# A change to a kernel

A Trainium2 kernel in Tile. Each change is traced through the code before it is run; then its result is given, and at the end why.

## The inputs

From the reference program:

~~~python
D_MODEL = 1024
BATCH = 1
SEQ = 256
DEPTH = 2
HEAD_DIM = 64
HEADS_A = 8
HEADS_B = 8
HEADS_C = 8
WIDTH = HEADS_A * HEAD_DIM
N_BRANCH = 3
ROPE_DIM = HEAD_DIM // 4
ROPE_THETA = 500000.0
MOBA_BLOCK = 256
MOBA_TOPK = 3
MOBA_Q_CHUNK = 32
IDX_HEADS = 8
IDX_DIM = 64
DSA_TOPK_MAX = 256
Q_BLOCK = 128
RMS_EPS = 1e-6
SECTION_SIZES = (
    WIDTH, WIDTH, WIDTH, WIDTH,
    WIDTH, WIDTH, WIDTH, WIDTH,
    WIDTH, WIDTH, WIDTH, WIDTH,
    IDX_HEADS * IDX_DIM, IDX_DIM, IDX_HEADS,
    HEADS_C,
    N_BRANCH * D_MODEL,
)
D_IN = sum(SECTION_SIZES)
SPLIT_POINTS = tuple(int(v) for v in np.cumsum(SECTION_SIZES)[:-1])
GRID_W = 64
CTX_LEN = 256
N_FOURIER_GROUPS = 4
FOURIER_GROUP_DIM = D_MODEL // 8
FOURIER_WIDTH = N_FOURIER_GROUPS * FOURIER_GROUP_DIM
N_SGU_HEADS = 4
SGU_HEAD_DIM = D_MODEL // 8
SGU_WIDTH = N_SGU_HEADS * SGU_HEAD_DIM
CHUNK = 128
EVEN_IN_WIDTH = FOURIER_WIDTH + 2 * SGU_WIDTH
EVEN_OUT_WIDTH = FOURIER_WIDTH + SGU_WIDTH
NA_HEADS = 16
def setup_inputs(seed=0):
    out = dict(first_inputs(seed))
    for name, value in second_inputs(seed + 1).items():
        if name != "x":
            out[name + "_2"] = value
    return out
def setup_inputs(seed=0):
    import zlib
    import numpy as np
    out = dict(_drawn_inputs(seed))
    spreads = {}
    factors = {'norm_gain': 3.842,
     'even_b_s_2': 3.418,
     'odd_q_g_2': 8.0,
     'odd_k_g_2': 8.0,
     'odd_rpb_2': 38.052,
     'ffn_conv_b_2': 8.0}
    for name, (base, spread) in spreads.items():
        noise = np.random.default_rng([zlib.crc32(name.encode()), seed]).standard_normal(out[name].shape)
        drawn = base * np.exp(spread * noise) if base else spread * noise
        out[name] = __import__('jax').numpy.asarray(drawn.astype(out[name].dtype))
    for name, factor in factors.items():
        out[name] = (out[name] * factor).astype(out[name].dtype)
    return out
~~~

## The kernel

This version passes the check below. Parts that the changes do not touch are left out, as marked.

~~~python
from contextlib import ExitStack
import numpy as np
import concourse.bass as bass
import concourse.tile as tile
from concourse import mybir
from concourse._compat import with_exitstack
F32 = mybir.dt.float32
F32R = mybir.dt.float32r
I32 = mybir.dt.int32
BF16 = mybir.dt.bfloat16
AF = mybir.ActivationFunctionType
ALU = mybir.AluOpType
AX = mybir.AxisListType
PSUM = bass.MemoryType.PSUM
P = 128
D = 1024
S = 256
KD = D // P
# ... lines 19 to 23 left out
EPS = 1e-6
# ... lines 25 to 66 left out
for _n, _w in (
    ("ng0", 8), ("ng1", 8), ("n1g0", 8), ("n1g1", 8), ("n2g0", 8), ("n2g1", 8),
# ... lines 69 to 75 left out
def tile_model(ctx: ExitStack, tc: tile.TileContext, A: dict, out: bass.AP, dbg=None):
    nc = tc.nc
    PE, ACT, DVE, POOL, SP = nc.tensor, nc.scalar, nc.vector, nc.gpsimd, nc.sync
    cp = ctx.enter_context(tc.tile_pool(name="cp", bufs=1))
    wp = ctx.enter_context(tc.tile_pool(name="wp", bufs=1))
    sp = ctx.enter_context(tc.tile_pool(name="sp", bufs=1))
    dp = ctx.enter_context(tc.tile_pool(name="dp", bufs=1, space=bass.MemoryType.DRAM))
    pm = ctx.enter_context(tc.tile_pool(name="pm", bufs=1, space=PSUM))
    px = ctx.enter_context(tc.tile_pool(name="px", bufs=1, space=PSUM))
    turn = [0]
    def ps_mm(name):
        if turn[0] is not None:
            turn[0] += 1
            if turn[0] % 4 == 0:
                return px.tile([P, 512], F32, tag="x", bufs=1, name=name)
        return pm.tile([P, 512], F32, tag="mm", bufs=3, name=name)
    def ps_at(name):
        return pm.tile([P, 512], F32, tag="at", bufs=2, name=name)
    def ps_tr(name):
        return pm.tile([P, 512], F32, tag="tr", bufs=2, name=name)
# ... lines 96 to 106 stand in the diff
    def C2(t, name, a=0, b=None):
        o, w = _C[name]
        return t[:, o - _C1 + a:o - _C1 + (w if b is None else b)]
    def V(name, a=0, b=None):
        o, w = _V[name]
        return vec[:, o + a:o + (w if b is None else b)]
    cs = cp.tile([P, 16], F32, name="cs")
    ident = C("ident")
    uid = [0]
    def nm(s):
        uid[0] += 1
        return f"{s}{uid[0]}"
    barrier = []
# ... lines 120 to 127 left out
    def piece(src):
        _, nk, cn = src.shape
        pool, nr, nw = rings[npiece[0] % len(rings)]
        npiece[0] += 1
        raw = pool.tile([P, nk, cn], F32, tag="raw", bufs=nr, name=nm("raw"))
        SP.dma_start(raw, src)
        hi = pool.tile([P, nk, cn], F32R, tag="whi", bufs=nw, name=nm("whi"))
        lo = pool.tile([P, nk, cn], F32R, tag="wlo", bufs=nw, name=nm("wlo"))
        behind(ACT.activation(hi, raw, AF.Copy))
        behind(DVE.tensor_sub(lo, raw, hi.bitcast(F32)))
        return hi, lo, nk
    filler = [None]
    owed = [0]
    def fill(n=1):
        owed[0] = owed[0] + n if filler[0] is not None else 0
# ... lines 143 to 145 left out
        for _ in range(n):
# ... lines 147 to 149 left out
    def load_ahead(key, src, n=4):
        p = ahead.setdefault(key, [])
        while len(p) < n:
            k = 2 * len(p)
            p.append(piece(src[:, k:k + 2, :]))
    def chunk(src, step=2, key=None):
        kt = src.shape[1]
        p = ahead.pop(key, [])
        return p + [piece(src[:, k:min(k + step, kt), :]) for k in range(step * len(p), kt, step)]
    pending = []
    def later(fn):
        pending.append(fn)
# ... lines 162 to 165 left out
    def mm_group(pieces, targets):
        n = len(pending)
        kt = sum(n for _, _, n in pieces)
        k0 = 0
        for hi, lo, nk in pieces:
            for t in targets:
                for i in range(nk):
                    t(k0 + i, hi[:, i, :], lo[:, i, :], k0 + i == 0, k0 + i == kt - 1)
            k0 += nk
        flush(n)
    def tok_target(ps, xh, xl, tsl):
        def step(k, hi, lo, first, last):
            PE.matmul(ps, xh[:, k, tsl], hi, start=first, stop=False)
            PE.matmul(ps, xh[:, k, tsl], lo, start=False, stop=False)
            PE.matmul(ps, xl[:, k, tsl], hi, start=False, stop=last)
        return step
    def feat_target(ps, m, xh, xl):
        msl = slice(m * P, (m + 1) * P)
        def step(k, hi, lo, first, last):
            PE.matmul(ps, hi[:, msl], xh[:, k, :], start=first, stop=False)
            PE.matmul(ps, hi[:, msl], xl[:, k, :], start=False, stop=False)
            PE.matmul(ps, lo[:, msl], xh[:, k, :], start=False, stop=last)
        return step
    def mm_feat4(name, pieces, xh, xl):
        pss = [ps_mm(nm(name)) for _ in range(2)]
        for c in range(2):
            sl = slice(c * S, c * S + S)
            mm_group(pieces, [feat_target(pss[b][:, sl], 2 * b + c, xh, xl) for b in range(2)])
        return pss
    def keep_up(ps, n, w):
        for _ in range(n):
            PE.matmul(ps[:, 0:256], w[:, 0:P], w[:, 256:512], start=True, stop=True)
    def mm_row(name, pieces, xh, xl, tsl, use):
        ps = ps_mm(nm(name))
        mm_group(pieces, [tok_target(ps, xh, xl, tsl)])
# ... lines 201 to 206 stand in the diff
        i = sp.tile([P, n], I32, tag="rni", bufs=2, name=nm("rsi"))
        y = sp.tile([P, n], F32, tag="rny", bufs=4, name=nm("rsy"))
        t = sp.tile([P, n], F32, tag="rnt", bufs=2, name=nm("rst"))
        DVE.tensor_scalar(i, v.bitcast(I32), 1, None, op0=ALU.arith_shift_right)
        DVE.tensor_scalar(y.bitcast(I32), i, -1.0, float(0x5F3759DF), op0=ALU.mult, op1=ALU.add)
        for _ in range(3):
            DVE.tensor_mul(t, y, y)
            DVE.scalar_tensor_tensor(t, t, -0.5, v, op0=ALU.mult, op1=ALU.mult)
            DVE.scalar_tensor_tensor(y, t, 1.5, y, op0=ALU.add, op1=ALU.mult)
        return y
    class Row:
        def __init__(self, ap, junk="jx", table=True):
            self.ap, self.junk, self.table = ap, junk, table
        def square(self, a, w=512):
            if a == 0:
                self.ss = sp.tile([P, 4], F32, tag="rss", bufs=8, name=nm("rss"))
                self.u = sp.tile([P, 1], F32, tag="rsu", bufs=8, name=nm("rsu"))
            s_ = self.last = self.ss[:, a // 256:a // 256 + 1]
            junk = sp.tile([P, 512], BF16, tag=self.junk, bufs=1, name=nm("junk"))
            ACT.activation(junk[:, :w], self.ap[:, a:a + w], AF.Square, accum_out=s_)
            if a == 0:
                DVE.tensor_scalar(self.u, s_, 1.0 / D, EPS, op0=ALU.mult, op1=ALU.add)
                if not self.table:
                    return
                w_ = sp.tile([P, 1], F32, tag="rsr", bufs=8, name=nm("rsr"))
                ACT.activation(w_, self.u, AF.Sqrt)
            elif a + w < D:
                DVE.scalar_tensor_tensor(self.u, s_, 1.0 / D, self.u, op0=ALU.mult, op1=ALU.add)
        def rstd(self):
            v = sp.tile([P, 1], F32, tag="rsv", bufs=8, name=nm("rsv"))
            if not self.table:
                DVE.scalar_tensor_tensor(v, self.last, 1.0 / D, self.u, op0=ALU.mult, op1=ALU.add)
                return rsqrt(v, 1)
            r = sp.tile([P, 1], F32, tag="rsr", bufs=8, name=nm("rsr"))
            y = sp.tile([P, 1], F32, tag="rsy", bufs=8, name=nm("rsy"))
            t = sp.tile([P, 1], F32, tag="rst", bufs=8, name=nm("rst"))
            ACT.activation(r, self.last, AF.Sqrt, scale=1.0 / D, bias=self.u)
            DVE.scalar_tensor_tensor(v, self.last, 1.0 / D, self.u, op0=ALU.mult, op1=ALU.add)
            DVE.tensor_scalar_mul(v, v, -0.5)
            DVE.reciprocal(y, r)
            DVE.scalar_tensor_tensor(t, y, v, y, op0=ALU.mult, op1=ALU.mult)
            DVE.scalar_tensor_tensor(y, t, 1.5, y, op0=ALU.add, op1=ALU.mult)
            return y
        def scaled(self):
            y = self.rstd()
            xs = sp.tile([P, D], F32, tag="big", bufs=2, name=nm("xs"))
            DVE.tensor_scalar_mul(xs, self.ap, y)
            return xs
# ... lines 255 to 264 stand in the diff
                    k = 4 * g + i
                    PE.transpose(ps[:, i * P:(i + 1) * P], xs[:, k * P:(k + 1) * P], ident)
                for i in range(4):
                    k = 4 * g + i
                    src, ga = ps[:, i * P:(i + 1) * P], gains[:, k:k + 1]
                    if i == 3 or even and i == 1:
                        if shifts is None:
                            ins = DVE.tensor_scalar_mul(f[:, i, :], src, ga)
                        else:
                            ins = DVE.tensor_scalar(f[:, i, :], src, ga, shifts[:, k:k + 1], op0=ALU.mult, op1=ALU.add)
                    elif shifts is None:
                        ins = ACT.activation(f[:, i, :], src, AF.Copy, scale=ga)
                    else:
                        ins = ACT.activation(f[:, i, :], src, AF.Identity, scale=ga, bias=shifts[:, k:k + 1])
                    yield ins
                hd = hh[:, 4 * g:4 * g + 4, o:o + P]
                a = ACT.activation(hd, f, AF.Copy)
                yield a
                d = DVE.tensor_sub(hl[:, 4 * g:4 * g + 4, o:o + P], f, hd.bitcast(F32))
                yield d
            if last:
                barrier[:] = [a.ins, d.ins]
    def split_to(hi, lo, src):
        ACT.activation(hi, src, AF.Copy)
        DVE.tensor_sub(lo, src, hi.bitcast(F32))
    modd = dp.tile([2, 2, 6 * D], F32, name="modd")
    ada_pool = [None]
    def ada(tasks):
        tiles = [(layer, g, k) for layer, g in tasks for k in range(KD)]
        raws, biases = {}, {}
        def load(i):
            if i >= len(tiles):
                return
            layer, g, k = tiles[i]
            raws[i] = ada_pool[0].tile([P, 1024], F32, tag="adaw", bufs=2, name=nm("adaw"))
            SP.dma_start(raws[i], A["ada_w"][layer, g, :, k, :])
        def reduce(layer, g, acc, n):
            ps = ps_tr(nm("pada"))
# ... lines 303 to 306 left out
            r = sp.tile([P, 2, 256], F32, tag="t512", bufs=4, name=nm("adar"))[:, 0:n, :]
# ... lines 308 to 310 left out
            for j in range(4):
                o = g * 1024 + j * 256
                SP.dma_start(modd[layer:layer + 1, 0:n, o:o + 256], r[32 * j:32 * j + 1])
# ... lines 314 to 316 left out
        for i, (layer, g, k) in enumerate(tiles):
            rows_ = range(2 if layer == 0 or g < 2 else 1)
            n = len(rows_)
            if k == 0:
                if i:
                    reduce(*done_)
                acc = ada_pool[0].tile([P, 2, D], F32, tag="adaa", bufs=1, name=nm("adaa"))
                bias = biases[layer, g] = ada_pool[0].tile([P, 256], F32, tag="adab", bufs=1, name=nm("adab"))
                for j in range(4):
                    o = g * 1024 + j * 256
                    SP.dma_start(bias[32 * j:32 * j + 32, :], A["ada_b"][layer:layer + 1, o:o + 256].broadcast_to([32, 256]))
            raw = raws.pop(i)
            for s in rows_:
                c = cs[:, 2 * k + s:2 * k + s + 1]
                if k == 0:
                    behind(DVE.tensor_scalar_mul(acc[:, s, :], raw, c))
                else:
                    behind(DVE.scalar_tensor_tensor(acc[:, s, :], raw, c, acc[:, s, :], op0=ALU.mult, op1=ALU.add))
            load(i + 2)
            done_ = layer, g, acc, n
            yield 1
        reduce(*done_)
    def block1(pa):
        scope = ExitStack()
        pt = scope.enter_context(tc.tile_pool(name="pt", bufs=1, reuse_waits="tile", side="right"))
        fb = pa.tile([P, 2, 8], F32, name="fb")
        one = pa.tile([P, 1], F32, name="one")
        DVE.memset(one, 1.0)
        def rope(q3, t):
            h = q3.shape[1]
            tmp = pt.tile([P, 8, 16], F32, tag="rope", bufs=1, name=nm("rope"))[:, :h, :]
            cos = C("cos", t * 16, t * 16 + 16).unsqueeze(1).broadcast_to([P, h, 16])
            sin = C("sin", t * 16, t * 16 + 16).unsqueeze(1).broadcast_to([P, h, 16])
            DVE.tensor_mul(tmp[:, :, 0:8], q3[:, :, 8:16], sin[:, :, 0:8])
# ... lines 351 to 373 stand in the diff
                        for h in range(4):
                            PE.transpose(ps2[:, h * P:(h + 1) * P], qs[:, h * P:(h + 1) * P], ident)
                        DVE.tensor_copy(dst[:, :, tok(t)], ps2.rearrange("p (h t) -> p h t", h=4))
                    later(turn_)
                fill()
            def plain_T(pieces, scale, dst):
# ... lines 380 to 391 stand in the diff
                g = pt.tile([P, 4, S], F32, tag="g", bufs=2, name=nm("g"))
                for m, ps in zip((0, 2), mm_feat4("pg", pieces, hh, hl)):
                    th = sp.tile([P, 512], F32, tag="t512", bufs=4, name=nm("th"))
                    ACT.activation(th, ps, AF.Tanh, scale=0.5)
                    DVE.scalar_tensor_tensor(g[:, m:m + 2, :].rearrange("p a t -> p (a t)"), th, 1.0, ps,
                                             op0=ALU.add, op1=ALU.mult)
                fill()
                return g
            def attend(qT, kT, v, g, mask0, mask1, oh, ol, between, terms=None):
                def scores(hp):
                    mx = pt.tile([P, 4], F32, tag="mx", bufs=3, name=nm("mx"))
                    sm_ = pt.tile([P, 4], F32, tag="sum", bufs=3, name=nm("sum"))
                    pss = [ps_at(nm("psc")) for j in range(2)]
                    for qs_, ks_, o_, n in ((slice(0, 128), slice(0, 128), 0, 128),
                                            (slice(128, 256), slice(0, 256), 128, 256)):
                        if terms is not None:
                            for j in range(2):
                                o = 64 * j + 32 * (hp % 2)
                                PE.matmul(pss[j][:, o_:o_ + 256], terms[0][o:o + 4, hp // 2, qs_],
                                          terms[1][o:o + 4, hp // 2, :], start=True, stop=False, tile_position=(o, 0))
                        for j in range(2):
                            PE.matmul(pss[j][:, o_:o_ + n], qT[64 * j:64 * j + 64, hp, qs_],
                                      kT[64 * j:64 * j + 64, hp, ks_], start=terms is None, stop=True)
                    pr = []
                    for j in range(2):
                        ps = pss[j]
                        s_ = pt.tile([P, 384], F32, tag="s", bufs=3, name=nm("s"))
                        DVE.tensor_tensor_reduce(s_[:, 0:128], ps[:, 0:128], mask0, -1.0, BIG, ALU.add, ALU.min,
                                                 mx[:, 2 * j:2 * j + 1])
                        DVE.tensor_tensor_reduce(s_[:, 128:384], ps[:, 128:384], mask1, -1.0, BIG, ALU.add, ALU.min,
                                                 mx[:, 2 * j + 1:2 * j + 2])
                        for q, sl in ((0, slice(0, 128)), (1, slice(128, 384))):
                            ACT.activation(s_[:, sl], s_[:, sl], AF.Exp, scale=-1.0,
                                           bias=mx[:, 2 * j + q:2 * j + q + 1],
                                           accum_out=sm_[:, 2 * j + q:2 * j + q + 1])
                        pr.append(s_)
# ... lines 428 to 432 left out
                def mix(hp, pr):
                    pT = []
                    for j in range(2):
                        ps = ps_tr(nm("ppT"))
                        for b in range(3):
                            PE.transpose(ps[:, b * P:(b + 1) * P], pr[j][:, b * P:(b + 1) * P], ident)
                        t_ = pt.tile([P, 384], F32, tag="pT", bufs=3, name=nm("pT"))
                        ACT.activation(t_, ps[:, :384], AF.Copy)
                        pT.append(t_)
                    return pT
                def values_(hp, pT):
                    po = ps_tr(nm("po"))
                    for j in range(2):
                        h = 2 * hp + j
                        PE.matmul(po[64 * j:64 * j + 64, 0:256], v[:, 0, h * 64:h * 64 + 64], pT[j][:, 0:256],
                                  start=True, stop=False)
                    for j in range(2):
                        h = 2 * hp + j
                        PE.matmul(po[64 * j:64 * j + 64, 128:256], v[:, 1, h * 64:h * 64 + 64], pT[j][:, 256:384],
                                  start=False, stop=True)
                    o = pt.tile([P, S], F32, tag="t256", bufs=3, name=nm("o"))
                    DVE.tensor_mul(o, po[:, :S], g[:, hp, :])
                    split_to(oh[:, hp, :], ol[:, hp, :], o)
                pr = None
                for i in range(5):
                    nxt = scores(i) if i < 4 else None
                    pT = mix(i - 1, pr) if i else None
                    if between:
                        between.pop(0)()
                    if i == 4:
                        later(lambda: values_(3, pT))
                    elif i:
                        values_(i - 1, pT)
                    pr = nxt
            qki = pa.tile([P, 8, S], F32, tag="qk", bufs=3, name=nm("qki"))
            qi, ki = qki[:, 0:4, :], qki[:, 4, :]
# ... lines 469 to 482 stand in the diff
            lf = pt.tile([P, 2, 8], F32, tag="lf", name=nm("lf"))
            az = pt.tile([P, 2, 8], F32, tag="az", name=nm("az"))
            DVE.tensor_tensor(z, sm[:, :, 72:80], fb[:, l, :].unsqueeze(1).broadcast_to([P, 2, 8]), op=ALU.add)
            DVE.tensor_scalar_min(lf, z, 0.0)
            DVE.scalar_tensor_tensor(az, lf, -2.0, z, op0=ALU.mult, op1=ALU.add)
            ACT.activation(az, az, AF.Exp, scale=-1.0)
            ACT.activation(az, az, AF.Ln, bias=one)
            DVE.tensor_sub(lf, lf, az)
            cumT = [pt.tile([P, 2, S], F32R, tag=f"cumT{i}", name=nm("cumT")) for i in range(2)]
            sel = []
            def forget():
                ps = ps_tr(nm("pcum"))
                PE.matmul(ps[:, 0:8], C("tri"), lf[:, 0, :], start=True, stop=True)
                PE.matmul(ps[:, 8:16], C("ones"), lf[:, 0, :], start=True, stop=False)
                PE.matmul(ps[:, 8:16], C("tri"), lf[:, 1, :], start=False, stop=True)
                cum = pt.tile([P, 2, 8], F32, tag="cum", name=nm("cum"))
                DVE.tensor_copy(cum, ps[:, 0:16])
                part = pt.tile([P, 2, 2, 8], F32R, tag="cumr", name=nm("cumr"))
                split_to(part[:, 0], part[:, 1], cum)
                part = part.bitcast(F32)
                for i in range(2):
                    z = sp.tile([P, 2, 8, 32], F32, tag="t512", bufs=4, name=nm("cumz"))
                    POOL.memset(z, 0.0)
                    POOL.memset(z[:, :, :, 2 - 2 * i:4 - 2 * i], 1.0)
                    for j in range(2):
                        for h in range(2):
                            DVE.tensor_scalar_mul(
                                z.rearrange("p t (g h x) r -> p t g h x r", g=2, h=2)[:, :, :, h, :, 2 * i + j],
                                part[:, j].rearrange("p t (g x h) -> p t g x h", g=2, h=2)[:, :, :, :, h],
                                1.0 - 2.0 * i)
                    ps = ps_tr(nm("pcz"))
                    for g in range(2):
                        for t in range(2):
                            PE.transpose(ps[:, (2 * g + t) * P:(2 * g + t + 1) * P],
                                         z[:, t, 4 * g:4 * g + 4, :].rearrange("p h r -> p (h r)"), ident)
                    ACT.activation(cumT[i].rearrange("p g t -> p (g t)"), ps, AF.Copy)
# ... lines 519 to 530 left out
            def select_(t):
                n = (t + 1) * P
                cm = C("m0") if t == 0 else C("m1")
                acc = pt.tile([P, n], F32, tag=f"acc{t}", name=nm("acc"))
                DVE.memset(acc, 0.0)
                per = 512 // n
                for h0 in range(0, 8, 2 * per):
                    pss = [ps_at(nm("pix")) for j in range(2)]
                    rs = []
                    for i in range(per):
                        for j in range(2):
                            hs = slice(64 * j, 64 * j + 64)
                            PE.matmul(pss[j][:, i * n:i * n + n], qi[hs, h0 // 2 + i, tok(t)], ki[hs, :n],
                                      start=True, stop=True)
                    for j in range(2):
                        r = sp.tile([P, 512], F32, tag="t512", bufs=4, name=nm("r"))
                        ACT.activation(r, pss[j], AF.Relu)
                        rs.append(r)
                    for i in range(per):
                        for j in range(2):
                            h = h0 + 2 * i + j
                            DVE.scalar_tensor_tensor(acc, rs[j][:, i * n:i * n + n], wi[:, t, h:h + 1], acc,
                                                     op0=ALU.mult, op1=ALU.add)
                DVE.tensor_add(acc, acc, cm)
                yield
                cur, rest = acc, pt.tile([P, S], F32, tag="wk", bufs=1, name=nm("wk"))[:, :n]
                for r in range(8):
                    m8 = pt.tile([P, 8], F32, tag="m8", bufs=2, name=nm("m8"))
                    DVE.max(m8, cur)
                    DVE.match_replace(rest, m8, cur, -BIG)
                    cur = rest
                    if r % 2:
                        yield
                DVE.tensor_tensor(acc, cur, acc, op=ALU.is_equal)
                DVE.scalar_tensor_tensor(acc, acc, NEG, cm, op0=ALU.mult, op1=ALU.min)
                sel.append(acc)
            def project(b):
                r = {}
                qk = pa.tile([P, 8, S], F32, tag="qk", bufs=3, name=nm("qk"))
# ... lines 570 to 580 stand in the diff
                r["qT"], r["kT"] = qT, kT
                return r, [lambda: heads(0, 0.125, qT), lambda: heads(1, 1.0, kT), v_, g_]
            outs = []
            mac = pa.tile([P, KD, S], F32, tag="mac", name=nm("mac"))
            merged = []
            def merge(n):
                ths = []
                def gate_(c2):
                    if n == 2 and c2 == 0:
                        merged.extend(pa.tile([P, KD, S], F32R, tag="qk", bufs=3, name=nm("mh")) for _ in range(2))
                    pcs = chunk(W[13 + 2 * n + c2])
                    ths.clear()
                    for ps in mm_feat4("pmg", pcs, hh, hl):
                        th = pa.tile([P, 512], F32, tag="mth", bufs=2, name=nm("mth"))
                        ACT.activation(th, ps, AF.Tanh, scale=0.5)
                        ths.append(th)
                    fill()
                def branch_(c2):
                    pcs = chunk(A["w_branch"][l, n, c2])
                    for m, ps in zip((0, 2), mm_feat4("py", pcs, outs[n][0], outs[n][1])):
                        k = c2 * 4 + m
                        th = ths[m // 2]
                        mk = mac[:, k:k + 2, :].rearrange("p a t -> p (a t)")
                        if n == 0:
                            DVE.scalar_tensor_tensor(mk, th, 1.0, ps, op0=ALU.add, op1=ALU.mult)
                        else:
                            DVE.scalar_tensor_tensor(th, th, 1.0, ps, op0=ALU.add, op1=ALU.mult)
                            DVE.tensor_add(mk, mk, th)
                        if n == 2:
                            split_to(merged[0][:, k:k + 2, :].rearrange("p a t -> p (a t)"),
# ... lines 611 to 613 left out
            def branch(b, r, between):
                oh = pa.tile([P, 4, S], F32R, tag="oh", bufs=2, name=nm("oh"))
                ol = pa.tile([P, 4, S], F32R, tag="ol", bufs=2, name=nm("ol"))
                m0, m1 = (sel[0], sel[1]) if b == 1 else (C("m0"), C("m1"))
                attend(r["qT"], r["kT"], r["v"], r["g"], m0, m1, oh, ol, between, cumT if b == 2 else None)
                outs.append((oh, ol))
                if dbg is not None and l == 0:
                    for hp in range(4):
                        o = pt.tile([P, S], F32, tag="t256", bufs=3, name=nm("dbgo"))
                        DVE.tensor_add(o, oh[:, hp, :].bitcast(F32), ol[:, hp, :].bitcast(F32))
                        SP.dma_start(dbg["o"][b, hp], o)
            def run(steps):
                for f in steps:
                    f()
            r0, steps = project(0)
            selection = select()
            def also(f, n):
                def g():
                    f()
                    for _ in range(n):
                        next(selection, None)
                return g
            for f, n in zip(steps, (0, 2, 3, 1)):
                f()
# ... lines 638 to 643 stand in the diff
            branch(0, r0, [also(f, n) for f, n in zip(steps, (1, 1, 1, 10))])
            filler[0] = modulation
            r2, steps = project(2)
            branch(1, r1, steps)
            run(merge(0))
            branch(2, r2, merge(1))
            if l == 1:
                flush()
                scope.close()
                begin2()
            run(merge(2))
            mh, ml = merged
            for c2 in range(2):
                pcs = chunk(A["w_out"][l, c2])
                if c2 == 0 and l == 1:
                    context2()
                def add(t):
# ... lines 661 to 667 stand in the diff
                if c2 == 0:
                    pss = [ps_mm(nm("pw")) for t in range(2)]
                    mm_group(pcs, [tok_target(pss[t], mh, ml, tok(t)) for t in range(2)])
                    for t in range(2):
                        add(t)(pss[t], 0, 512)
                    fill()
                    if l == 1:
# ... lines 675 to 719 stand in the diff
            y = xr[t].rstd()
            for n in range(2):
# ... lines 722 to 732 stand in the diff
    def begin2():
        nonlocal b2, mod, c_sb
        b2 = ctx.enter_context(tc.tile_pool(name="b2", bufs=1, reuse_waits="tile", side="right"))
        c_sb = b2.tile([P, 2, D], F32, name="c_sb")
        SP.dma_start(c_sb, A["ctx"].rearrange("(t p) d -> p t d", p=P))
        mod = b2.tile([P, 2, 2, 2, 16], F32, name="mod")
        load_mod(0, 0)
    def context2():
        for t in range(2):
            rows[t] = Row(c_sb[:, t, :], "jc", False)
            for n in range(2):
                rows[t].square(n * 512)
            h0(t)
            rows[t].table = True
    def load_mod(l, i):
        r = b2.tile([32, P], F32, tag="modr", bufs=2, name=nm("modr"))
        n = 2 if (l, i) != (1, 1) else 1
        for s in range(n):
            SP.dma_start(r[16 * s:16 * s + 16, :],
                         modd[l, s, 3 * D * i:3 * D * i + 2 * D].rearrange("(k p) -> k p", p=P))
        ps = ps_tr(nm("pmod"))
        w = 16 * n
        PE.transpose(ps[:, 0:w], r[0:w, :], ident[0:w, 0:w])
        DVE.tensor_copy(mod[:, l, i, 0:n].rearrange("p s k -> p (s k)"), ps[:, 0:w])
    def load_gates(pool, l, i, ss, tag=None):
        o = (2 + 3 * i) * D
        gb = pool.tile([P, len(ss), D], F32, tag=tag or "gb", bufs=1, name=nm("gb"))
        for s in ss:
            SP.dma_start(gb[:, s, :], modd[l, s:s + 1, o:o + D].broadcast_to([P, D]))
        return gb
    def gain(l, s, i, g):
        t = b2.tile([P, 8], F32, name=nm("gain"))
        DVE.scalar_tensor_tensor(t, mod[:, l, i, s, 8:16], 1.0, g, op0=ALU.add, op1=ALU.mult)
        return t, mod[:, l, i, s, 0:8]
    def store(t, a, w):
        SP.dma_start(out[(t - 2) * P:(t - 1) * P, a:a + w], rows[t].ap[:, a:a + w])
    def residual(t, gb, half, done=None):
# ... lines 770 to 772 left out
            tmp = sp.tile([P, 512], F32, tag="t512", bufs=4, name=nm("res"))[:, :w]
# ... lines 774 to 782 left out
    gains = {}
# ... lines 784 to 793 left out
    class Normed:
        def __init__(self, l, i, g, first=None):
            self.key, self.g, self.hh, self.first, self.held = (l, i), g, None, first, []
        def __call__(self, t):
            if self.hh is None:
                self.hh = Halves(*(b2.tile([P, 4, 512], F32R, tag=f"hh{i}", name=nm("hh")) for i in range(2)))
                self.hl = Halves(*(b2.tile([P, 4, 512], F32R, tag=f"hl{i}", name=nm("hl")) for i in range(2)))
# ... lines 801 to 807 left out
            xs = rows[t].scaled()
            steps = rows[t].norm_steps(ga, sh, self.hh, self.hl, t * P, t == 3, xs, self.key == (1, 1))
# ... lines 810 to 823 left out
    def even(pb, hn, done):
        T = 512
        hh, hl = hn.hh, hn.hl
        ada_pool[0] = pb
        filler[0] = ada([(0, 4)])
        W = A["even_in"]
# ... lines 830 to 840 left out
            sq = sp.tile([P, 512], F32, tag="t512", bufs=4, name=nm("gq"))[:, :n]
# ... lines 842 to 848 left out
        for t in range(4):
# ... lines 850 to 852 left out
            sq = sp.tile([P, 512], F32, tag="t512", bufs=4, name=nm("vq"))
            ACT.activation(sq, vn[:, t, :], AF.Square)
            ss = sp.tile([P, 4], F32, tag="vss", bufs=2, name=nm("vss"))
# ... lines 856 to 880 left out
        def tokens(s, g, abh, abl):
            ps = ps_at(nm("pfa"))[:, :S]
            first = True
            for t in range(2):
                for j, w in enumerate(("tokc", "toks")):
                    for a_, c_ in ((abh, dfh), (abh, dfl), (abl, dfh)):
                        PE.matmul(ps, a_[:, t, j * P:j * P + P], C2(c_, w, t * S, t * S + S),
                                  start=first, stop=t == 1 and j == 1 and a_ is abl)
                        first = False
            sl = slice(s * S, s * S + S)
            split_to(ah[:, g, sl], al[:, g, sl], ps)
        def gating(t):
# ... lines 893 to 896 left out
            b_ = sp.tile([P, 4, P], F32, tag="t512", bufs=4, name=nm("sg"))
# ... lines 898 to 936 left out
    def ffn(l, pf, ss, hn, done):
# ... lines 938 to 942 left out
        hh, hl = hn.hh[:, :, base:], hn.hl[:, :, base:]
# ... lines 944 to 951 left out
        for half in range(2):
# ... lines 953 to 989 left out
                g = sp.tile([P, 512], F32, tag="t512", bufs=4, name=nm("fg"))[:, :T]
                th = sp.tile([P, 512], F32, tag="t512", bufs=4, name=nm("ft"))[:, :T]
# ... lines 992 to 1004 left out
            for n in range(2):
                acc = {(t, 0): ps_mm(nm("pfd")) for t in toks}
                halves = half == 1 and n == 1 and l == 1
                if halves:
                    acc[3, 1] = ps_at(nm("pfd"))
                def step(t, k, hi, lo, i, c=0):
                    tsl = slice(t * P - base, t * P - base + P)
# ... lines 1012 to 1017 left out
                k, last = 0, []
# ... lines 1019 to 1038 left out
    def odd(po, hn, done):
        T = 512
        hh, hl = hn.hh, hn.hl
        W = A["odd_qkv"]
# ... lines 1043 to 1050 left out
        def qk(ci, toks, g, dh, dl, o):
            pcs = chunk(W[ci], key="ok" if ci == 2 else None)
            for tt in ((0, 1), (2,), (3,)) if ci == 2 else [toks[i:i + 2] for i in range(0, len(toks), 2)]:
                pss = [ps_mm(nm("poq")) for t in tt]
                mm_group(pcs, [tok_target(p_, hh, hl, slice(t * P, t * P + P)) for p_, t in zip(pss, tt)])
                for ps, t in zip(pss, tt):
                    sq = po.tile([P, 512], F32, tag="oq", bufs=3, name=nm("oq"))
                    ACT.activation(sq, ps, AF.Square)
                    ss = sp.tile([P, 8], F32, tag="oss", bufs=4, name=nm("oss"))
# ... lines 1060 to 1084 left out
        def scores(hp, qT, kT, bank):
# ... lines 1086 to 1094 left out
            for q, j in ((0, 0), (0, 1), (1, 0), (1, 1)):
                h, ps = 2 * hp + j, pss[j][q]
                rb = po.tile([P, 160], F32, tag="orb", bufs=3, name=nm("orb"))
# ... lines 1098 to 1100 left out
                b_ = bias[:, nb[0] % 3, :]
# ... lines 1102 to 1130 left out
        def attend(hps, qT, kT, v, banks, between, first):
            pr = None
            for i in range(5):
                nxt = scores(hps[i], qT, kT, banks[0]) if i < 4 else None
# ... lines 1135 to 1143 left out
        def out_products(n, k0, ts, pcs=None):
# ... lines 1145 to 1152 left out
        for c2 in range(2):
# ... lines 1154 to 1158 left out
            first = vals(4 + c2, v)
# ... lines 1160 to 1180 left out
    with tc.tile_pool(name="pa", bufs=1, reuse_waits="tile") as pa:
# ... lines 1182 to 1187 left out
    with tc.tile_pool(name="pb", bufs=1, reuse_waits="tile") as pb:
# ... lines 1189 to 1191 left out
    with tc.tile_pool(name="pf", bufs=1, reuse_waits="tile") as pf:
# ... lines 1193 to 1196 left out
    with tc.tile_pool(name="po", bufs=1, reuse_waits="tile") as po:
        odd(po, h2, h3)
    dump("4")
    with tc.tile_pool(name="pg", bufs=1, reuse_waits="tile") as pg:
# ... lines 1201 to 1206 left out
def lay_out(i):
# ... lines 1208 to 1210 left out
    o["w_in"] = np.stack([np.concatenate([_tiles(w[l][:, :6656]), _tiles(w[l][:, 6736:])]) for l in range(2)])
    sm = np.zeros((2, D, P), np.float32)
# ... lines 1213 to 1218 left out
    o["even_in"] = _tiles(i["even_w_in_2"][0])
# ... lines 1220 to 1253 left out
~~~

## The check

Each version is built for the chip and then run in the instruction-level simulator with its race detector on. The run must end, and the outputs must be finite and agree with the reference within bounds. A version can fail by a data race, a semaphore race, a deadlock, NaN or inf, wrong values, a read of memory that it has not written, or a refusal by the build. The simulator fills memory that was never written with NaN and refuses most reads of bytes that still belong to an earlier tile. Tile gives a tile its slot at its first write; tiles of one tag take their slots in the order in which the code first writes them, while other ready work may be reordered; a deadlock over slots is found when the kernel is built. The race detector takes semaphore waits and drains, with what follows from them, as order. Queue order serves between TensorE's matmuls and transposes, except in the row-tile case below; on another engine it does not order a compute instruction's write after an earlier compute instruction's read, whatever the distance. It also counts as data races, when nothing orders them, two engines on one PSUM bank and 32-partition quadrant, reads included; two matmuls from different row tiles of one tiling mode into one bank and quadrant; and two Pool instructions in which different Q7 cores both read or both write the same 16 partitions, the cores being counted from each operand's start partition. A wait on an engine's compute instruction covers its earlier compute instructions. Most reads of SBUF or PSUM bytes last written under another tensor's name are refused, padding included.

## Change 1, to the kernel above

~~~diff
--- before.py
+++ after.py
@@ -96,11 +96,10 @@
     cst = cp.tile([P, _C1], F32, name="cst")
     vec = cp.tile([P, _VN], F32, name="vec")
     x_sb = cp.tile([P, 2, D], F32, name="x_sb")
+    SP.dma_start(cst[:, 0:P], A["cst"][:, 0:P])
     for n in range(2):
         SP.dma_start(x_sb[:, 0, n * 512:n * 512 + 512], A["x"][0:P, n * 512:n * 512 + 512])
-    SP.dma_start(cst[:, 0:P], A["cst"][:, 0:P])
     SP.dma_start(vec, A["vec"])
-    SP.dma_start(x_sb[:, 1, :], A["x"][P:2 * P, :])
     def C(name, a=0, b=None):
         o, w = _C[name]
         return cst[:, o + a:o + (w if b is None else b)]
@@ -201,6 +200,15 @@
         use(ps, 512, 512)
     def mm_tok(ps, pieces, xh, xl, tsl):
         mm_group(pieces, [tok_target(ps, xh, xl, tsl)])
+    def mm_parts(rows_, pieces, xh, xl):
+        n, k0 = len(pieces), 0
+        for j, (hi, lo, nk) in enumerate(pieces):
+            for ps, tsl in rows_:
+                for part, (x_, w_) in enumerate(((xh, hi), (xl, hi), (xh, lo))):
+                    for i in range(nk):
+                        PE.matmul(ps, x_[:, k0 + i, tsl], w_[:, i, :], start=j == part == i == 0,
+                                  stop=j == n - 1 and part == 2 and i == nk - 1)
+            k0 += nk
     def mm_feat(ps, pieces, m, xh, xl):
         mm_group(pieces, [feat_target(ps, m, xh, xl)])
     def rsqrt(v, n):
@@ -255,10 +263,10 @@
         def norm_T(self, gains, shifts, hh, hl, o, last, xs=None):
             for _ in self.norm_steps(gains, shifts, hh, hl, o, last, xs):
                 pass
-        def norm_steps(self, gains, shifts, hh, hl, o, last, xs=None, even=False):
+        def norm_steps(self, gains, shifts, hh, hl, o, last, xs=None, even=False, halves=(0, 1)):
             if xs is None:
                 xs = self.scaled()
-            for g in range(2):
+            for g in halves:
                 ps = ps_tr(nm("pT"))
                 f = sp.tile([P, 4, P], F32, tag="t512", bufs=4, name=nm("hf"))
                 for i in range(4):
@@ -351,23 +359,47 @@
             DVE.tensor_mul(tmp[:, :, 8:16], q3[:, :, 0:8], sin[:, :, 8:16])
             DVE.tensor_mul(q3[:, :, 0:16], q3[:, :, 0:16], cos)
             DVE.tensor_add(q3[:, :, 0:16], q3[:, :, 0:16], tmp)
-        def layer(l, hT, done, first):
+        def layer(l, raw, hT, root, done, first):
             W = A["w_in"][l]
             hh, hl = hT
+            rh, rl = raw
+            rs = []
             def tok(t):
                 return slice(t * P, (t + 1) * P)
+            def normalize():
+                ps = ps_tr(nm("prb"))
+                for t in range(2):
+                    b_ = sp.tile([P, P], F32, tag="t512", bufs=4, name=nm("rb"))
+                    DVE.tensor_scalar_mul(b_, C("ones"), rs[0][:, t:t + 1])
+                    PE.matmul(ps[:, tok(t)], b_, ident, start=True, stop=True)
+                rb = pt.tile([P, S], F32, tag="t256", bufs=3, name=nm("rb"))
+                DVE.tensor_copy(rb, ps[:, :S])
+                for g in range(2):
+                    ks = slice(4 * g, 4 * g + 4)
+                    f = sp.tile([P, 4, S], F32, tag="big", bufs=2, name=nm("hn"))
+                    DVE.tensor_add(f, rh[:, ks, :].bitcast(F32), rl[:, ks, :].bitcast(F32))
+                    DVE.tensor_mul(f, f, rb.unsqueeze(1).broadcast_to([P, 4, S]))
+                    split_to(hh[:, ks, :], hl[:, ks, :], f)
             def heads_T(pieces, kind, scale, dst):
                 pss = [ps_mm(nm("pq")) for t in range(2)]
-                tg = [tok_target(pss[t], hh, hl, tok(t)) for t in range(2)]
+                xh, xl = (hh, hl) if kind == "rope" else raw
+                if kind == "first" and l == 0:
+                    mm_parts([(pss[t], tok(t)) for t in range(2)], pieces, xh, xl)
+                elif kind == "first":
+                    for t in range(2):
+                        mm_group(pieces, [tok_target(pss[t], xh, xl, tok(t))])
+                else:
+                    mm_group(pieces, [tok_target(pss[t], xh, xl, tok(t)) for t in range(2)])
                 if kind == "first":
-                    for t in range(2):
-                        mm_group(pieces, [tg[t]])
-                else:
-                    mm_group(pieces, tg)
+                    rs.append(root())
+                    rs.append(sp.tile([P, 2], F32, tag="rs8", bufs=1, name=nm("rs8")))
+                    DVE.tensor_scalar_mul(rs[1], rs[0], 0.125)
+                if kind != "rope":
+                    r_ = rs[0] if scale == 1.0 else rs[1]
                 for t in range(2):
                     ps = pss[t]
                     qs = pt.tile([P, 512], F32, tag="qs", bufs=2, name=nm("qs"))
-                    ACT.activation(qs, ps, AF.Copy, scale=scale)
+                    ACT.activation(qs, ps, AF.Copy, scale=scale if kind == "rope" else r_[:, t:t + 1])
                     rope(qs.rearrange("p (h d) -> p h d", h=8), t)
                     def turn_(t=t, qs=qs):
                         ps2 = ps_tr(nm("pqT"))
@@ -380,12 +412,12 @@
                 for m, ps in zip((0, 2), mm_feat4("pq", pieces, hh, hl)):
                     ACT.activation(dst[:, m:m + 2, :].rearrange("p a t -> p (a t)"), ps, AF.Copy, scale=scale)
                 fill()
-            def values(pieces):
+            def values(pieces, b):
                 v = pt.tile([P, 2, 512], F32, tag="v", bufs=2, name=nm("v"))
                 pss = [ps_mm(nm("pv")) for t in range(2)]
-                mm_group(pieces, [tok_target(pss[t], hh, hl, tok(t)) for t in range(2)])
+                mm_group(pieces, [tok_target(pss[t], *((hh, hl) if b else raw), tok(t)) for t in range(2)])
                 for t in range(2):
-                    ACT.activation(v[:, t, :], pss[t], AF.Copy)
+                    ACT.activation(v[:, t, :], pss[t], AF.Copy, scale=1.0 if b else rs[0][:, t:t + 1])
                 fill()
                 return v
             def gates(pieces):
@@ -469,14 +501,15 @@
             heads_T(chunk(W[12], key=f"qi{l}"), "first", 1.0, qi)
             sw = chunk(A["w_sm"][l], 8)
             ps = ps_mm(nm("psm"))
-            mm_feat(ps[:, :S], sw, 0, hh, hl)
+            mm_feat(ps[:, :S], sw, 0, rh, rl)
             smT = pt.tile([P, S], F32, tag="t256", bufs=3, name=nm("smT"))
             ACT.activation(smT, ps[:, :S], AF.Copy)
             sm = pt.tile([P, 2, P], F32, tag="sm", name=nm("sm"))
             ps = ps_tr(nm("psm"))
             for t in range(2):
                 PE.transpose(ps[:, tok(t)], smT[:, tok(t)], ident)
-            DVE.tensor_copy(sm, ps[:, :S])
+            for t in range(2):
+                DVE.tensor_scalar_mul(sm[:, t, :], ps[:, tok(t)], rs[0][:, t:t + 1])
             wi = pt.tile([P, 2, 8], F32, tag="wi", name=nm("wi"))
             DVE.tensor_scalar_mul(wi, sm[:, :, 64:72], float(np.float32(8 ** -0.5 * 64 ** -0.5)))
             z = pt.tile([P, 2, 8], F32, tag="z", name=nm("z"))
@@ -570,11 +603,11 @@
                 qT, kT = qk[:, 0:4, :], qk[:, 4:8, :]
                 def heads(i, scale, dst):
                     if b < 2:
-                        heads_T(chunk(W[4 * b + i]), "rope", scale, dst)
+                        heads_T(chunk(W[4 * b + i]), "rope" if b else "raw", scale, dst)
                     else:
                         plain_T(chunk(W[4 * b + i]), scale, dst)
                 def v_():
-                    r["v"] = values(chunk(W[4 * b + 2]))
+                    r["v"] = values(chunk(W[4 * b + 2]), b)
                 def g_():
                     r["g"] = gates(chunk(W[4 * b + 3]))
                     flush()
@@ -638,6 +671,8 @@
                 if f is steps[0]:
                     forget()
                     index_keys()
+                if f is steps[1]:
+                    normalize()
                 for _ in range(n):
                     next(selection, None)
             r1, steps = project(1)
@@ -661,7 +696,8 @@
                     def use(ps, a, w):
                         xs = xr[t].ap[:, a:a + w]
                         DVE.scalar_tensor_tensor(xs, ps, 0.25, xs, op0=ALU.mult, op1=ALU.add)
-                        xr[t].square(a, w)
+                        if l == 1:
+                            xr[t].square(a, w)
                         if a + w == D:
                             done(t)
                     return use
@@ -675,45 +711,54 @@
                         fill(1000)
                 else:
                     load_ahead(*first)
+                    if l == 0:
+                        later(lambda: [turn(t, 0) for t in range(2)])
                     for t in range(2):
                         mm_row("pw", pcs, mh, ml, tok(t), add(t))
         def h_tiles():
             return (pa.tile([P, KD, S], F32R, tag="hh", name=nm("hh")), pa.tile([P, KD, S], F32R, tag="hl", name=nm("hl")))
         ada_pool[0] = pa
-        hT = h_tiles()
-        w0 = pa.tile([P, 1], F32, name="w0")
-        ACT.activation(w0, one, AF.Sqrt)
+        raw, hT = h_tiles(), h_tiles()
+        def turn(t, g, last=False):
+            for _ in xr[t].norm_steps(V(turn.gain), None, *raw, t * P, last, xr[t].ap, halves=(g,)):
+                pass
+        def roots():
+            ss = sp.tile([P, 2, 2], F32, tag="rss", bufs=8, name=nm("rss"))
+            for t in range(2):
+                for n in range(2):
+                    junk = sp.tile([P, 512], BF16, tag="jx", bufs=1, name=nm("junk"))
+                    ACT.activation(junk, x_sb[:, t, n * 512:n * 512 + 512], AF.Square, accum_out=ss[:, t, n:n + 1])
+            v = sp.tile([P, 2], F32, tag="rsv", bufs=8, name=nm("rsv"))
+            DVE.tensor_add(v, ss[:, :, 0], ss[:, :, 1])
+            DVE.tensor_scalar(v, v, 1.0 / D, EPS, op0=ALU.mult, op1=ALU.add)
+            return rsqrt(v, 2)
+        turn.gain = "ng0"
         idle = sp.tile([P, 512], F32, tag="t512", bufs=4, name="idle")
         DVE.memset(idle, 0.0)
         ps = ps_at("pidle")
         with tc.high_priority():
-            keep_up(ps, 10, idle)
+            keep_up(ps, 4, idle)
+        load_ahead("qi0", A["w_in"][0][12], 1)
+        SP.dma_start(x_sb[:, 1, :], A["x"][P:2 * P, :])
         load_ahead("qi0", A["w_in"][0][12])
         SP.dma_start(cst[:, P:], A["cst"][:, P:_C1])
         with tc.high_priority():
             for t in range(2):
-                for n in range(2):
-                    xr[t].square(n * 512)
-                xs = xr[t].scaled()
-                steps = xr[t].norm_steps(V("ng0"), None, hT[0], hT[1], t * P, t == 1, xs)
+                turn(t, 0)
                 if t == 0:
-                    for _ in range(5):
-                        next(steps)
-                    keep_up(ps, 4, xs)
-                for _ in steps:
-                    pass
+                    keep_up(ps, 5, x_sb[:, 0, :])
+                turn(t, 1, t == 1)
         for l in range(2):
             SP.dma_start(fb[:, l, :], A["fbias"][l:l + 1, :].broadcast_to([P, 8]))
         behind(ACT.activation(cs, V("c"), AF.Tanh, scale=0.5))
         DVE.scalar_tensor_tensor(cs, cs, 1.0, V("c"), op0=ALU.add, op1=ALU.mult)
-        nxt = []
         modulation = ada([(0, g) for g in range(4)])
         def done0(t):
-            if t == 0:
-                nxt.append(h_tiles())
-            xr[t].norm_T(V("ng1"), None, nxt[0][0], nxt[0][1], t * P, True)
-            if t == 0:
-                load_ahead("qi1", A["w_in"][1][12])
+            def rest():
+                turn(t, 1, True)
+                if t == 0:
+                    load_ahead("qi1", A["w_in"][1][12])
+            later(rest)
         def done1(t):
             if t == 0:
                 load_ahead("ev", A["even_in"][2])
@@ -722,11 +767,12 @@
                 xs = xr[t].ap[:, n * 512:n * 512 + 512]
                 DVE.scalar_tensor_tensor(xs, xs, y, fg[:, n * 512:n * 512 + 512], op0=ALU.mult, op1=ALU.mult)
                 xr[t].square(n * 512)
-        layer(0, hT, done0, ("qi1", A["w_in"][1][12], 2))
+        turn.gain = "ng1"
+        layer(0, raw, hT, roots, done0, ("qi1", A["w_in"][1][12], 2))
         filler[0] = None
         fg = pa.tile([P, D], F32, name="fg")
         SP.dma_start(fg, A["final_gain"][0:1, :].broadcast_to([P, D]))
-        layer(1, nxt[0], done1, ("ev", A["even_in"][2], 2))
+        layer(1, raw, hT, roots, done1, ("ev", A["even_in"][2], 2))
     xr = [Row(x_sb[:, t, :]) for t in range(2)]
     rows = [None, None, xr[0], xr[1]]
     b2 = mod = c_sb = None
~~~

### Trace

1. The diff, hunk by hunk.
 - Loads: the `cst[:, 0:P]` load goes first, and the `x_sb[:, 1, :]` load moves to after the first `load_ahead`.
 - `mm_parts` is new: matmuls into two `ps_mm` banks, part by part.
 - `norm_steps` gains `halves`.
 - `layer` takes `raw` and `root`. `normalize` is new (tags `tr`, `t512`, `t256`, `big`). `heads_T` picks `raw` or `hT` and scales by `rs`.
 - `values`, the `sm` path and `heads` move to raw inputs with a scale afterwards. `normalize()` runs after `steps[1]`.
 - `square` runs only for `l == 1`, and `turn(t, 0)` is deferred.
 - `raw, hT = h_tiles(), h_tiles()`. `turn` and `roots` are new, `w0` and `nxt` go, `done0` defers `rest`, and both layers get the same `raw` and `hT`.

2. Loads. `turn(0, 0)` reads `x_sb[:, 0, 0:512]`, `ident` and `vec`, all loaded above it. `turn(1, 0)` reads `x_sb[:, 1, :]`, whose load stands before the loop. `normalize` reads `C("ones")`, which comes with `cst[:, P:]`, also earlier. Each reader has a writer in program order, and Tile supplies the waits.

3. `mm_parts` with 4 pieces, nk = 2. At j = 0, part 0, i = 0, `start=j == part == i == 0` is true for each row's own bank. At j = 1, `k0` is 2 and start is false. At j = 3, part 2, i = 1, stop is true. Each row is one accumulation group of 24 matmuls in its own tile. By the Trainium skill's PSUM page, a start clears the written-bits of its own bank only, so interleaving the two rows harms neither. The function does not flush, but it serves only the first product of layer 0, where no visible line has queued anything.

4. Algebra of the deferred scale. `turn` writes x·gain, split into `raw`. A product with tokens on output partitions may be multiplied by `rs[0][:, t:t + 1]` afterwards, as in `heads_T`, `values` and the `sm` copy after its transpose. For `normalize`, `b_[k, m] = rs[k]` and the matmul with `ident` give out[m, n] = rs[n], the token factor along the free axis. `rb.unsqueeze(1).broadcast_to([P, 4, S])` then matches `f`. In `roots`, `ss` is [P, 2, 2]; two halves are summed, divided by 1024, and EPS is added before `rsqrt(v, 2)`. The per-partition scale operands are fp32 [P, 1]. The values agree.

5. Could layer 1 read `raw` for token tile 1 before it is written? In layer 0 with c2 = 1, the deferred lambda runs at the flush of `mm_row(0)`. `done0(0)` then queues `rest`, which runs at the flush of `mm_row(1)`, and `done0(1)` queues the last `rest`. In layer 1, "first" runs `mm_group` for t = 0, whose flush runs `turn(1, 1, True)`, and only then t = 1. The read for t = 1 follows its write; `flush` itself is left out, but it is called with the count taken at entry.

6. The name `turn` inside `block1` hides the outer list for the code of `block1`. `ps_mm` is defined outside and still finds the list. No printed line in `block1` subscripts it.

7. Storage of `raw` and `hT`. The maker is unchanged: `pa.tile([P, KD, S], F32R, tag="hh", name=nm("hh"))`, and likewise `tag="hl"`. Neither call gives `bufs`. The pool is `tc.tile_pool(name="pa", bufs=1, reuse_waits="tile")`, so tag `hh` has one slot and tag `hl` has one. Other tags that need more in the same pool say so, such as `tag="qk", bufs=3` and `tag="oh", bufs=2`.

8. Did the earlier code fit that? It called `h_tiles()` once for `hT` and again in `done0` at t = 0, when all layer-0 reads of the first pair had been issued. The new pair took the slot after the old one's last read. One slot served, one pair after the other.

9. Are the two pairs live together now? `raw, hT = h_tiles(), h_tiles()` gives four tiles. `turn(0, 0)` first writes `rh` and `rl`, so they take the single slots. The first write of `hT` is in `normalize`: `split_to(hh[:, ks, :], hl[:, ks, :], f)` with g = 0. It needs the `hh` slot, which is freed only when every accessor of `rh` is done.

10. Accessors of `rh` that come after that write: `normalize` with g = 1 reads `rh[:, 4:8, :]`; `values` with b = 0 reads `raw`, as `v_` is `steps[2]`; the turns at the end of layer 0 write `raw` again; layer 1 reads it throughout. The release of `rh` therefore waits on layer 1.

11. Does the circle close? Layer 1's `raw` comes from `xr[t].ap` after the residual, which needs the output product, the merge and `gates`, and those read `hh`. So `hh` waits for the release of `rh`, the release waits for layer-1 accesses, and these wait for `hh`. No reordering of ready work breaks it. The low tiles make the same circle on tag `hl`.

12. Other slots, briefly. `rs8` with `bufs=1` is taken anew in layer 1 after its last layer-0 reader. `rny` has 4 slots, and the two `rb`-named `t512` scratch tiles are short-lived. The tag `big` holds 1024 fp32, the size of `f`. Nothing there blocks.

13. Weighing. The arithmetic, the PSUM groups and the deferred turns hold. The one fault found is two simultaneously live tile pairs on single-slot tags. It lies on every schedule and is met while slots are allotted, before any value is computed. The expectation is a deadlock over slots reported at the build.

Verdict before the run: it deadlocks (chance of passing: 4 in 100).

### Result

The version deadlocked.

~~~text
DeadlockException: Deadlock detected!
Tile acc772_4241 (needed by I-4242, InstMemset from kernel.py::568) is waiting for a slot of tag 'acc0' of pool 'pt' (bufs=1); all of that tag's slots are held by acc115_605.
Tile acc820_4511 (needed by I-4512, InstMemset from kernel.py::568) is waiting for a slot of tag 'acc1' of pool 'pt' (bufs=1); all of that tag's slots are held by acc163_875.
Tile adab520_2849 (needed by I-2850, InstDMACopy from kernel.py::335) is waiting for a slot of tag 'adab' of pool 'pa' (bufs=1); all of that tag's slots are held by adab354_1832.
Tile hh3_92 (needed by I-598, InstActivation from kernel.py::296) is waiting for a slot of tag 'hh' of pool 'pa' (bufs=1); all of that tag's slots are held by hh1_90.
Tile whi188_946 (needed by I-948, InstActivation from kernel.py::135) is waiting for a slot of tag 'whi' of pool 'wp' (bufs=6); all of that tag's slots are held by whi147_746, whi150_752, whi153_758, whi156_764, whi182_934, whi185_940.
Tile pix168_891 (needed by I-893, InstMatmult from kernel.py::576) is waiting for a slot of tag 'at' of pool 'pm' (bufs=2); all of that tag's slots are held by pix164_877, pix165_878.
Tile raw215_1068 (needed by I-1069, InstDMACopy from kernel.py::132) is waiting for a slot of tag 'raw' of pool 'wp' (bufs=3); all of that tag's slots are held by raw187_944, raw190_950, raw212_1062.
Tile adaa519_2848 (needed by I-2854, InstTensorScalarPtr from kernel.py::340) is waiting for a slot of tag 'adaa' of pool 'pa' (bufs=1); all of that tag's slots are held by adaa353_1831.
Tile adaw521_2856 (needed by I-2857, InstDMACopy from kernel.py::308) is waiting for a slot of tag 'adaw' of pool 'pa' (bufs=2); all of that tag's slots are held by adaw473_2567, adaw516_2831.
If the tiles on a line above must be live at the same time, raise bufs= for their tag or give some of them another tag.
  line 1296, in kernel: with tile.TileContext(nc) as tc:
~~~

## Trying a fix

Steps 7 to 11 found it: hh3_92, first written by I-598, waits for tag hh of pool pa (bufs=1), held by hh1_90. Two more 8 KiB buffers would likely strain SBUF. Raw pairs renewed per layer can borrow mac and qk while those slots are idle.

~~~diff
--- before.py
+++ after.py
@@ -713,4 +713,5 @@
                     load_ahead(*first)
                     if l == 0:
+                        turn.raw = raw_tiles()
                         later(lambda: [turn(t, 0) for t in range(2)])
                     for t in range(2):
@@ -719,7 +720,10 @@
             return (pa.tile([P, KD, S], F32R, tag="hh", name=nm("hh")), pa.tile([P, KD, S], F32R, tag="hl", name=nm("hl")))
         ada_pool[0] = pa
-        raw, hT = h_tiles(), h_tiles()
+        def raw_tiles():
+            return (pa.tile([P, KD, S], F32R, tag="mac", name=nm("rh")),
+                    pa.tile([P, KD, S], F32R, tag="qk", bufs=3, name=nm("rl")))
+        hT = h_tiles()
         def turn(t, g, last=False):
-            for _ in xr[t].norm_steps(V(turn.gain), None, *raw, t * P, last, xr[t].ap, halves=(g,)):
+            for _ in xr[t].norm_steps(V(turn.gain), None, *turn.raw, t * P, last, xr[t].ap, halves=(g,)):
                 pass
         def roots():
@@ -734,4 +738,5 @@
             return rsqrt(v, 2)
         turn.gain = "ng0"
+        turn.raw = raw_tiles()
         idle = sp.tile([P, 512], F32, tag="t512", bufs=4, name="idle")
         DVE.memset(idle, 0.0)
@@ -769,9 +774,9 @@
                 xr[t].square(n * 512)
         turn.gain = "ng1"
-        layer(0, raw, hT, roots, done0, ("qi1", A["w_in"][1][12], 2))
+        layer(0, turn.raw, hT, roots, done0, ("qi1", A["w_in"][1][12], 2))
         filler[0] = None
         fg = pa.tile([P, D], F32, name="fg")
         SP.dma_start(fg, A["final_gain"][0:1, :].broadcast_to([P, D]))
-        layer(1, raw, hT, roots, done1, ("ev", A["even_in"][2], 2))
+        layer(1, turn.raw, hT, roots, done1, ("ev", A["even_in"][2], 2))
     xr = [Row(x_sb[:, t, :]) for t in range(2)]
     rows = [None, None, xr[0], xr[1]]
~~~

Raw tiles are last read by the first branch's values, before the next qk tile and the first write of mac. At the layer's end mac is spent, and merged holds only two of three qk slots. So hT keeps hh and hl alone, and no tag grows. The risks are an early allocation over the shared tags, a left-out reader of those tiles, or a numeric fault that the deadlock hid. The printed order makes passing likely. Chance of passing: 82 in 100.

The patched version passed the check.

The pass confirms that raw pairs renewed per layer fit the idle `mac` and `qk` slots; the patched version was not run on a chip. It cures the fault and keeps the whole change, but ties the writes of `mac` and of a later `qk` tile to the raw reads. The forecast's "before the next qk tile" holds for `project(1)`'s tile; `project(0)`'s is written earlier, in a free slot. The SBUF strain remains a guess, untested.

## Why change 1 failed

The rule, from the code and the message: tiles of one tag that must be live at the same time need as many slots, and a slot comes free only after the last access to its tile. Before the change `done0` made its second pair only once the reads of the first had been issued, so the single slots passed from one pair to the next.

On a chip. The build stops while the instructions are being ordered, so no program exists and nothing reaches a chip.

The trace in hindsight. Steps 7, 9, 10 and 11 decided it: one slot, two live pairs, and a release that waits on layer 1. Step 10 overstates one thing: layer 1 does not read `raw` throughout, since after `values` with b = 0 its products read `hh` and `hl`; nor does the circle need layer 1, since the turns at the end of layer 0 write `raw` again and already depend on products that read `hh`. Step 3's claim that nothing is queued at the first product and step 5's flush order rest on left-out lines; both steps mark this. The deadlock settled the slot question only. The patched version keeps `mm_parts`, the scale applied afterwards, `roots` and the deferred turns, so its pass supports steps 3, 4 and 5.

To carry over. When a change makes a second set of tiles under a tag that has no slot left for it, list the accesses to the first set that follow the second set's first write; if every tile that holds a slot of the tag has one that depends on that write, the build deadlocks.
